# A change to a kernel

A Trainium2 kernel in raw Bass. Each change is traced through the code before it is run; then its result is given, and at the end why.

## The inputs

From the reference program:

~~~python
D_MODEL = 1024
BATCH = 1
SEQ = 256
DEPTH = 2
HEAD_DIM = 64
MIX_WIDTH = D_MODEL
FOX_HEADS = MIX_WIDTH // (4 * HEAD_DIM)
MOBA_HEADS = MIX_WIDTH // (4 * HEAD_DIM)
RWKV_HEADS = MIX_WIDTH // (2 * HEAD_DIM)
FOX_WIDTH = FOX_HEADS * HEAD_DIM
MOBA_WIDTH = MOBA_HEADS * HEAD_DIM
RWKV_WIDTH = RWKV_HEADS * HEAD_DIM
RWKV_DECAY_LORA = 64
RWKV_ICLR_LORA = 64
RWKV_GATE_LORA = 160
RWKV_GN_EPS = 64e-5
FOX_IN = 3 * FOX_WIDTH + FOX_HEADS
MOBA_IN = 3 * MOBA_WIDTH
RWKV_IN = 3 * RWKV_WIDTH + RWKV_DECAY_LORA + RWKV_ICLR_LORA + RWKV_GATE_LORA
IN_WIDTH = FOX_IN + MOBA_IN + RWKV_IN
FOX_QBLOCK = 128
MOBA_BLOCK = 256
MOBA_TOPK = 3
MOBA_QCHUNK = 32
ROPE_THETA = 500000.0
ROPE_DIM = HEAD_DIM // 4
FFN_DIM = 2816
MEM_LEN = 256
XATTN_HEADS = 4
XATTN_HEAD_DIM = 128
XATTN_WIDTH = XATTN_HEADS * XATTN_HEAD_DIM
NORM_EPS = 1e-6
CONV_WIDTH = 512
CONV_KSIZE = 3
ATTN_HEADS = 8
ATTN_WIDTH = ATTN_HEADS * HEAD_DIM
IDX_HEADS = 8
IDX_DIM = 64
INDEX_TOPK = 256
Q_BLOCK = 128
def setup_inputs(seed=0):
    out = dict(first_inputs(seed))
    for name, value in second_inputs(seed + 1).items():
        if name != "x":
            out[name + "_2"] = value
    return out
def setup_inputs(seed=0):
    import zlib
    import numpy as np
    out = dict(_drawn_inputs(seed))
    spreads = {}
    factors = {'ffn1_norm': 2.978,
     'fox_q_gain': 8.0,
     'fox_k_gain': 8.0,
     'moba_q_gain': 8.0,
     'moba_k_gain': 8.0,
     'rwkv_k_k': 4.614,
     'rwkv_ln_w': 4.202,
     'rwkv_ln_b': 3.519,
     'xattn_norm': 8.0,
     'xattn_mem_norm': 8.0,
     'xattn_q_gain': 8.0,
     'xattn_k_gain': 8.0,
     'ffn2_norm': 3.615,
     'q_norm_g_2': 29.268,
     'k_norm_g_2': 32.713,
     'norm_g_2': 2.811,
     'pool_scale_2': 8.0}
    for name, (base, spread) in spreads.items():
        noise = np.random.default_rng([zlib.crc32(name.encode()), seed]).standard_normal(out[name].shape)
        drawn = base * np.exp(spread * noise) if base else spread * noise
        out[name] = __import__('jax').numpy.asarray(drawn.astype(out[name].dtype))
    for name, factor in factors.items():
        out[name] = (out[name] * factor).astype(out[name].dtype)
    return out
~~~

## The kernel

This version passes the check below. Parts that the changes do not touch are left out, as marked.

~~~python
import numpy as np
import concourse.bass as bass
from concourse import mybir
F32 = mybir.dt.float32
F32R = mybir.dt.float32r
BF16 = mybir.dt.bfloat16
I32 = mybir.dt.int32
ACT = mybir.ActivationFunctionType
ALU = mybir.AluOpType
AX = mybir.AxisListType.X
P = 128
S = 256
NT = S // P
D = 1024
# ... lines 15 to 18 left out
ZR = 1824
# ... lines 20 to 22 left out
UNITS_FFN = 6 * NJ
# ... lines 24 to 31 left out
ZQ, ZK, ZV, ZF, ZN = 0, 512, 1024, 1536, 1540
SLOTS = ("iq", "k", "q", "v", "pu", "pg", "cc", "cx", "cb", "cg", "ag")
PV_FFN1, PV_MIX, PV_X, PV_MEM, PV_FFN2, PV_XQ, PV_XK = 0, 8, 16, 24, 32, 40, 41
PV_MUL, PV_MUK, PV_MUR, PV_MUV, PV_KA, PV_KK, PV_RK, PV_A0, PV_N = 42, 45, 49, 53, 57, 61, 65, 69, 73
PV_XG = PV_N + 19
PV_OML, PV_OMK, PV_OMR, PV_OMV, PV_OMA = (PV_N + i for i in (0, 3, 7, 11, 15))
# ... lines 38 to 82 left out
class Signal:
    def __init__(self, nc, name, values, known):
        self.sem, self.n, self.values, self.known = nc.alloc_semaphore(name), 0, values, known
    def mark(self, ins, *what):
        self.n += 1
        if self.known:
            assert self.values[what] == self.n, what
        else:
            assert what not in self.values, what
            self.values[what] = self.n
        ins.then_inc(self.sem, 1)
    def __call__(self, *what):
        return self.sem, self.values[what] if self.known else 1
    def last(self):
        return self.sem, self.n
# ... lines 98 to 103 left out
class Program:
    def __init__(self, nc, a, values, known):
        self.nc, self.a = nc, a
        s = {n: Signal(nc, n, values.setdefault(n, {}), known) for n in SIGNALS}
        self.split_hi, self.split_lo, self.unit_used = s["split_hi"], s["split_lo"], s["unit_used"]
        self.turned, self.turned_hi, self.turned_lo = s["turned"], s["turned_hi"], s["turned_lo"]
        self.squares, self.mean_square, self.rstd = s["squares"], s["mean_square"], s["rstd"]
        self.tile_done = s["tile_done"]
        self.silu, self.h_ready, self.h_turned = s["silu"], s["h_ready"], s["h_turned"]
        self.ht_hi, self.ht_lo, self.x_done = s["ht_hi"], s["ht_lo"], s["x_done"]
        self.z_act, self.z_dve, self.z_act1 = s["z_act"], s["z_dve"], s["z_act1"]
        self.rw_pe, self.rw_act, self.rw_dve, self.rw_pool = s["rw_pe"], s["rw_act"], s["rw_dve"], s["rw_pool"]
# ... lines 116 to 134 left out
        self.AHI, self.ALO = sb("a_hi", [P, 8, S], F32R), sb("a_lo", [P, 8, S], F32R)
# ... lines 136 to 142 left out
        self.PS = nc.alloc_psum_tensor("ps", [P, 8 * 512], F32)
        self.places1()
        self.places2()
    def bank(self, b, n=512, nb=1):
        return self.PS[:, b * 512:b * 512 + (n if nb == 1 else nb * 512)]
    def c(self, name):
        o, n = COFF[name]
        return self.C[:, o:o + n]
# ... lines 151 to 159 left out
    def places1(self):
        self.top = 0
        self.XN, hsg = self.mem(NT, D), self.mem(2, NT, 256)
        self.H, self.SG = hsg[:, 0], hsg[:, 1]
        xn = self.XN.rearrange("p a b -> p (a b)")
        self.rows, self.LORA, self.PV, self.Z = self.mem(R_N), self.mem(3, 512), self.mem(96), self.mem(NT, ZN)
        self.LT0, self.LT1, self.wide = self.mem(S), self.mem(S), self.top
        self.AR, self.BK = self.mem(2, 4, S), self.mem(2, 4, S)
        self.E1, self.E2, self.E3 = self.mem(4, S), self.mem(4, S), self.mem(4, S)
        self.SGW, self.AT, self.KT, self.RT = self.mem(NT, 512), self.mem(4, S), self.mem(4, S), self.mem(4, S)
        self.VT, self.KA = (xn[:, i * 1024:(i + 1) * 1024].rearrange("p (h k) -> p h k", h=4) for i in range(2))
# ... lines 171 to 176 stand in the diff
        self.XG = [xn[:, 1024 + 512 * t:1536 + 512 * t].rearrange("p (h c) -> p h c", h=8) for t in range(NT)]
        flat = lambda x: x.rearrange("p h k -> p (h k)")
        by_token = lambda x: flat(x).rearrange("p (t c) -> p t c", t=NT)
        self.VAL, self.BWE, self.KWE, self.Y, self.G = (self.SGW, by_token(self.AT), by_token(self.E1),
                                                        by_token(self.KT), by_token(self.RT))
        self.RHS, self.U = flat(self.E2)[:, 0:512], flat(self.E2)[:, 512:1024]
        self.ST, self.STW = (flat(self.E3)[:, i * 512:(i + 1) * 512].rearrange("p (h c) -> p h c", h=4)
                             for i in range(2))
# ... lines 185 to 194 left out
        turned = hsg.rearrange("p a t b -> p (a t b)")
        self.mQK = turned.rearrange("p (h k) -> p h k", h=4)
# ... lines 197 to 202 left out
        self.aPT = {(True, 0): mk[:, 2048:2560], (True, 1): mk[:, 2560:3584], (False, 0): mk[:, 3584:4096],
                    (False, 1): flat(self.E3)}
        self.asq, self.atmp = t2[:, 0:1024], t2[:, 1024:1216]
        self.CR = t2[:, 1536:2048].rearrange("p (h k) -> p h k", h=2)
        self.R = t2[:, 1280:1280 + S]
        self.MEM = self.mem(8, S)
        both = self.MEM.rearrange("p k s -> p (k s)")
# ... lines 210 to 238 left out
    def sp_program(self):
# ... lines 240 to 247 left out
        sp.wait_ge(*self.x_done(DEPTH - 1, "out", 0))
        sp.dma_start(out[:, :, 0:512], self.X[:, :, 0:512]).then_inc(self.s_out, 16)
        sp.wait_ge(*self.x_done(DEPTH - 1, "out", 1, "first tile"))
        sp.dma_start(out[:, 0, 512:D], self.X[:, 0, 512:D]).then_inc(self.s_out, 16)
        sp.wait_ge(*self.x_done(DEPTH - 1, "out", 1))
# ... lines 253 to 262 left out
    def act_split(self, n=1):
        act = self.nc.scalar
        for _ in range(n):
# ... lines 266 to 268 left out
            if u >= RING:
                act.wait_ge(*self.unit_used(u - RING))
# ... lines 271 to 281 left out
    def pe_unit(self, jobs, ahi, alo, late=(), late_at=1, midway=None, between=None):
        pe = self.nc.tensor
        u, self.n_pe = self.n_pe, self.n_pe + 1
        i = u % RING
        pe.wait_ge(*self.split_lo(u))
        for n, (out, kk, kt, t, start) in enumerate(jobs):
            if between is not None and n == len(jobs) - 1:
                between()
            if n == late_at:
                for sem, value in late:
                    pe.wait_ge(sem, value)
            w = out.shape[1]
            a_h, a_l = ahi[:, kt, t * P:(t + 1) * P], alo[:, kt, t * P:(t + 1) * P]
            hi, lo = self.whi[i][:, kk, 0:w], self.wlo[i][:, kk, 0:w]
            pe.matmul(out, a_h, hi, start=start, stop=False, skip_group_check=True)
            pe.matmul(out, a_h, lo, start=False, stop=False, skip_group_check=True)
            last = pe.matmul(out, a_l, hi, start=False, stop=True, skip_group_check=True)
            if midway is not None and n == len(jobs) // 2 - 1:
                self.tile_done.mark(last, *midway)
        self.unit_used.mark(last, u)
        return u
    def pe_unit_turned(self, n, blocks, midway=None):
        pe = self.nc.tensor
        u, self.n_pe = self.n_pe, self.n_pe + 1
        i = u % RING
        pe.wait_ge(*self.split_lo(u))
        parts = [blocks] if midway is None else [blocks[:len(blocks) // 2], blocks[len(blocks) // 2:]]
        for part in parts:
            for kk in range(2):
                kt = 2 * n + kk
                for out, c, w, first in part:
                    hi, lo = self.whi[i][:, kk, c:c + w], self.wlo[i][:, kk, c:c + w]
                    pe.matmul(out, hi, self.AHI[:, kt, :], start=first and kt == 0, stop=False, skip_group_check=True)
                    pe.matmul(out, hi, self.ALO[:, kt, :], start=False, stop=False, skip_group_check=True)
                    last = pe.matmul(out, lo, self.AHI[:, kt, :], start=False, stop=True, skip_group_check=True)
            if part is not parts[-1]:
                midway(last)
        self.unit_used.mark(last, u)
    def pe_gemm(self, banks, nk, kt0=0, width=512, key=None, first=True, late=(), units=None):
        pe = self.nc.tensor
        for u in range(nk // 2) if units is None else units:
            if key is not None:
                pe.wait_ge(*self.turned_lo(key, kt0 + 2 * u + 1))
# ... lines 325 to 328 left out
    def pe_turn(self, key, cols, banks, ready, kt0=0):
        pe = self.nc.tensor
        for k, src in enumerate(cols):
            pe.wait_ge(*ready[k * len(ready) // len(cols)])
            if k >= len(banks):
                pe.wait_ge(*self.turned_lo(key, kt0 + k - len(banks)))
# ... lines 335 to 346 left out
    def act_turn_x(self, key, banks, gain, k0, n, slot=0):
        act = self.nc.scalar
        for k in range(k0, k0 + n):
            act.wait_ge(*self.turned(key, k))
            self.turned_hi.mark(act.activation(self.AHI[:, (k + slot) % 8, :], self.bank(banks[k % 4], S), ACT.Copy,
                                               scale=gain[:, k:k + 1]), key, k)
# ... lines 353 to 379 left out
    def act_turn(self, key, n, banks, gain=None, kt0=0):
        act = self.nc.scalar
        for k in range(n):
            act.wait_ge(*self.turned(key, kt0 + k))
            self.turned_hi.mark(act.activation(self.AHI[:, kt0 + k, :], self.bank(banks[k % len(banks)], S), ACT.Copy,
                                               scale=gain[:, k:k + 1] if gain is not None else 1.0), key, kt0 + k)
# ... lines 386 to 396 left out
    def tiles(self, src, n=8, skip=0):
        return [[src[:, t, skip + k * P:skip + (k + 1) * P] for t in range(NT)] for k in range(n)]
    def rs(self, slot, t=None):
        o = 72 + 4 * slot
        return self.SM[:, o:o + NT] if t is None else self.SM[:, o + t:o + t + 1]
    def act_squares(self, key, src, junk, slot=0):
# ... lines 403 to 419 left out
    def dve_add_half(self, l, what, h, banks, scale, unit, by_tile=False):
        dve = self.nc.vector
        if not by_tile:
            dve.wait_ge(*self.unit_used(unit))
        for t in range(NT):
            x = self.X[:, t, h * 512:(h + 1) * 512]
            if by_tile:
                dve.wait_ge(*(self.unit_used(unit) if t else self.tile_done(l, what, h)))
# ... lines 428 to 431 left out
    def pe_ffn(self, l, f, ready):
        pe = self.nc.tensor
        key, banks, last = (f, l), self.TURN_BANKS[f], NJ - 1
        for u in range(4):
            pe.wait_ge(*self.turned_lo(key, 2 * u + 1))
# ... lines 437 to 476 left out
        for kk in range(2):
# ... lines 478 to 491 left out
    def act_silu(self, l, f, j):
        act, key, u0 = self.nc.scalar, (f, l), self.unit(l, f)
        act.wait_ge(*self.unit_used(u0 + (3, 7, 11)[j] if j < 3 else u0 + 6 * j - 1))
        for t in range(NT):
            self.silu.mark(act.activation(self.SG[:, t, :], self.bank((2 if j == 1 else 4) + t, 256), ACT.Silu,
                                          scale=self.rs(0, t)), key, j, t)
    def act_h_turn(self, key, j):
        act = self.nc.scalar
        for kk in range(2):
            act.wait_ge(*self.h_turned(key, j, kk))
            self.ht_hi.mark(act.activation(self.h_place(j)[0][:, kk, :], self.bank(self.h_bank(j, kk), S), ACT.Copy),
                            key, j, kk)
    def act_ffn(self, l, f, gain):
# ... lines 505 to 515 left out
        act.wait_ge(*self.rstd(key))
# ... lines 517 to 537 left out
    def dve_h_turn(self, key, j):
        dve, (hi, lo) = self.nc.vector, self.h_place(j)
        for kk in range(2):
            dve.wait_ge(*self.ht_hi(key, j, kk))
            self.ht_lo.mark(dve.tensor_tensor(lo[:, kk, :], self.bank(self.h_bank(j, kk), S), hi[:, kk, :].bitcast(F32),
                                              ALU.subtract), key, j, kk)
    def dve_ffn(self, l, f, gain):
# ... lines 545 to 555 left out
        dve.wait_ge(*self.rstd(key))
# ... lines 557 to 571 left out
        unit = self.unit(l, f) + UNITS_FFN - 3
# ... lines 573 to 576 left out
    def pe_cols(self, blk, l, g, banks, width=512, need=(), late=(), key=None):
        pe = self.nc.tensor
        for sem, value in need:
            pe.wait_ge(sem, value)
        self.pe_gemm(banks, 8, width=width, key=key, late=late)
    def act_cols(self, blk, l, g, unit, dst, col, bank, width=512, func=ACT.Copy):
        act = self.nc.scalar
        act.wait_ge(*self.unit_used(unit))
        self.z_act.mark(act.activation(dst[:, 0, col:col + width], self.bank(bank, width), func, scale=self.rs(0, 0)),
                        blk, l, g)
    def act_cols1(self, blk, l, g, unit, dst, col, bank, width=512, func=ACT.Copy):
        act = self.nc.scalar
        act.wait_ge(*self.unit_used(unit))
        self.z_act1.mark(act.activation(dst[:, 1, col:col + width], self.bank(bank, width), func, scale=self.rs(0, 1)),
                         blk, l, g)
    def dve_cols(self, blk, l, g, unit, dst, col, bank, width=512):
        dve = self.nc.vector
        dve.wait_ge(*self.unit_used(unit))
# ... lines 595 to 608 left out
        m.mark(dve.tensor_tensor(x3, x3, sm.unsqueeze(2).to_broadcast([P, nh, hd]), ALU.mult), key, "scaled")
# ... lines 610 to 634 left out
    def act_turn_plain(self, key, dst, n, b, turned, m, gain=1.0):
        act = self.nc.scalar
        act.wait_ge(*turned)
# ... lines 638 to 650 left out
    def pe_probs(self, key, nh, nkt, SB, banks, m, ma, md):
        pe = self.nc.tensor
        todo = [(h, k) for h in range(nh) for k in range(nkt)]
        for g in range(len(todo) // 4):
# ... lines 655 to 659 left out
            for n, (h, k) in enumerate(todo[4 * g:4 * g + 4]):
                ins = pe.transpose(self.bank(b)[:, n * P:(n + 1) * P], SB[:, h, k * P:(k + 1) * P], self.c("ident"))
            m.mark(ins, key, "probs", g)
    def act_probs(self, key, n, PT, banks, mp, m):
        act = self.nc.scalar
        for g in range(0, n // 4, 2):
            act.wait_ge(*mp(key, "probs", g))
            m.mark(act.activation(PT[:, g * 512:(g + 1) * 512], self.bank(banks[g % len(banks)]), ACT.Copy),
# ... lines 668 to 687 left out
    def dve_values(self, key, nh, hd, out, sm, bank, mp, m):
# ... lines 689 to 691 left out
        m.mark(dve.tensor_tensor(out.rearrange("p (h d) -> p h d", h=nh),
                                 self.bank(bank, nh * hd).rearrange("p (h d) -> p h d", h=nh),
                                 sm.unsqueeze(2).to_broadcast([P, nh, hd]), ALU.mult), key, "out")
    def act_mix_squares(self, l):
        act = self.nc.scalar
        for h in range(2):
            cols = slice(h * 512, (h + 1) * 512)
            for t in range(NT):
                act.wait_ge(*(self.x_done(l, "ffn1", h) if t or h == 0 else self.x_done(l, "ffn1", h, "first tile")))
                self.squares.mark(act.activation(self.XN[:, t, cols], self.X[:, t, cols], ACT.Square,
                                                 accum_out=self.part[:, 2 * h + t:2 * h + t + 1]), ("mix", l), h, t)
    def dve_mix_scale(self, l):
        dve, x = self.nc.vector, self.rs(0)
        dve.wait_ge(*self.squares(("mix", l), 1, 1))
        self.mean_square.mark(dve.tensor_tensor(x, self.part[:, 0:2], self.part[:, 2:4], ALU.add), ("mix", l), "sum")
        dve.wait_ge(*self.mean_square(("mix", l), "sum"))
        self.mean_square.mark(dve.tensor_scalar(x, x, 1.0 / D, EPS, ALU.mult, ALU.add), ("mix", l))
# ... lines 709 to 732 stand in the diff
        return self.PV[0:w, at + i:at + i + 1]
    def dve_rw_params(self, l):
        dve = self.nc.vector
        dve.wait_ge(self.d_par, 16 * (l + 1))
        self.xa_dve.mark(dve.tensor_tensor(self.PV[:, PV_XG:PV_XG + 1], self.PV[:, PV_XQ:PV_XQ + 1],
                                           self.PV[:, PV_XK:PV_XK + 1], ALU.mult), "gains", l)
        self.rw_dve.mark(dve.tensor_scalar(self.PV[:, PV_OML:PV_OML + 19], self.PV[:, PV_MUL:PV_MUL + 19], -1.0, 1.0,
                                           ALU.mult, ALU.add), "params", l)
# ... lines 741 to 749 stand in the diff
        act.wait_ge(*self.rw_dve("low", l, 1))
# ... lines 751 to 765 stand in the diff
        dve.wait_ge(*self.unit_used(unit))
        dve.wait_ge(*self.rw_dve(*{"k": ("a e", l), "r": ("mixed", "k", l, 3), "v": ("mixed", "r", l, 3)}[name]))
        src = self.bank(bank, nb=2).rearrange("p (h k) -> p h k", h=4)
        self.rw_dve.mark(dve.tensor_tensor(self.ZR, src, self.R.unsqueeze(1).to_broadcast([P, 4, S]), ALU.mult),
                         "scaled", name, l)
    def act_rw_mix(self, l, name, dst, om):
        act = self.nc.scalar
        act.wait_ge(*self.rw_dve("scaled", name, l))
        for i in range(4):
            self.rw_act.mark(act.activation(dst[:, i, :], self.ZR[:, i, :], ACT.Copy, scale=self.pv(om, i)),
                             "mix", name, l, i)
    def dve_rw_mix(self, l, name, dst, mu, blocks=range(4)):
        dve = self.nc.vector
        for i in blocks:
            if i % 2 == 0:
                dve.wait_ge(*self.rw_act("mix", name, l, i + 1))
            y = dst[:, i, 1:S]
            self.rw_dve.mark(dve.scalar_tensor_tensor(y, self.ZR[:, i, 0:S - 1], self.pv(mu, i), y, ALU.mult, ALU.add),
                             "mixed", name, l, i)
# ... lines 785 to 791 stand in the diff
            self.rw_pe.mark(ins, "w", l, t)
        pe.wait_ge(*self.rw_dve("low", l, 2))
        for i in range(4):
# ... lines 795 to 804 stand in the diff
            act.wait_ge(*self.rw_pe("w", l, t))
            m.mark(act.activation(self.SGW[:, t, :], self.bank(4 + t), ACT.Sigmoid), "w", l, t)
# ... lines 807 to 815 stand in the diff
        for i in range(4):
            ins = pe.matmul(self.half((4 + 2 * t, 5 + 2 * t), i), self.SGW[:, t, i * P:(i + 1) * P], self.c("cums"),
                            start=True, stop=True, skip_group_check=True)
        self.rw_pe.mark(ins, "cum", l, t)
    def act_rw_decay(self, l, t):
        act, m = self.nc.scalar, self.rw_act
        src = self.bank(4 + 2 * t, nb=2).rearrange("p (h x) -> p h x", h=4)
        ts = slice(t * P, (t + 1) * P)
        act.wait_ge(*self.rw_pe("cum", l, t))
        m.mark(act.activation(self.E1[:, :, ts], src[:, :, 0:P], ACT.Exp), "exp cum", l, t)
        m.mark(act.activation(self.E2[:, :, ts], src[:, :, 0:P], ACT.Exp, scale=-1.0), "exp -cum", l, t)
        m.mark(act.activation(self.E3[:, :, ts], src[:, :, P:2 * P], ACT.Exp), "exp before", l, t)
        if t:
            act.wait_ge(*self.rw_act("exp cum", l, 1))
            m.mark(act.activation(self.wc, self.E1.rearrange("p h (c x) -> p h c x", c=4)[:, :, :, HD - 1], ACT.Copy),
                   "whole", l)
    def act_rw_keys(self, l):
        act, m = self.nc.scalar, self.rw_act
        for i in range(4):
            act.wait_ge(*self.rw_dve("mixed", "k", l, i))
            m.mark(act.activation(self.SQ[:, i, :], self.KT[:, i, :], ACT.Square, scale=self.pv(PV_KK, i)), "square", l, i)
    def act_rw_rates(self, l):
        act, m = self.nc.scalar, self.rw_act
        for i in range(4):
            m.mark(act.activation(self.KA[:, i, :], self.AT[:, i, :], ACT.Identity, scale=self.pv(PV_KA, i),
                                  bias=self.pv(PV_OMA, i)), "rate", l, i)
    def pe_rw_length(self, l):
        pe = self.nc.tensor
        pe.wait_ge(*self.rw_act("square", l, 3))
        for i in range(4):
            ins = pe.matmul(self.half((0, 1), i), self.c("head"), self.SQ[:, i, :], start=True, stop=True,
                            skip_group_check=True)
            if i % 2:
                self.rw_pe.mark(ins, "square sum", l, i // 2)
    def dve_rw_length(self, l):
        dve = self.nc.vector
        dve.wait_ge(*self.rw_pe("square sum", l, 1))
# ... lines 853 to 856 left out
    def act_rw_length(self, l):
# ... lines 858 to 861 left out
        for hp in range(2):
            m.mark(act.activation(self.SQ[:, 2 * hp:2 * hp + 2, :], self.SQ[:, 2 * hp:2 * hp + 2, :], ACT.Exp, scale=-0.5),
# ... lines 864 to 921 left out
    def pe_rw_by_token(self, l, name, src, banks, need):
        pe = self.nc.tensor
        for sem, value in need:
            pe.wait_ge(sem, value)
# ... lines 926 to 929 left out
    def act_rw_by_token(self, l, name, dst, banks):
        act = self.nc.scalar
        for t in range(NT):
            act.wait_ge(*self.rw_pe("by token", name, l, t))
# ... lines 934 to 957 left out
    def dve_rw_products(self, l, t, part):
        dve = self.nc.vector
        mask = self.c("mask4").unsqueeze(1).to_broadcast([P, 2, 256])
        for n in part:
            h0 = (0, 1, 4, 5)[n]
            dve.wait_ge(*self.rw_pe("products", l, t, n // 2))
# ... lines 964 to 970 left out
    def pool_rw_eye(self, l):
        pool = self.nc.gpsimd
        pool.wait_ge(*self.rw_dve("scaled", "v", l))
# ... lines 974 to 976 left out
    def dve_rw_inv0(self, l, t):
        dve, m, T = self.nc.vector, self.rw_dve, self.T2[t].rearrange("p a h c -> p a (h c)")
        low = self.c("lowT0").bitcast(I32).unsqueeze(1).to_broadcast([P, 4, HD])
# ... lines 980 to 985 left out
    def pe_rw_level(self, l, lv):
# ... lines 987 to 997 left out
        for t in range(NT):
            T, X = self.T2[t], self.XG[t]
            pe.wait_ge(*self.rw_act("X", l, t, lv))
            if lv > 1:
                pe.wait_ge(*self.rw_dve("turned", l, t, lv - 1))
# ... lines 1003 to 1008 left out
    def act_rw_level(self, l, lv):
        act = self.nc.scalar
        for t in range(NT):
            act.wait_ge(*self.rw_pe("level x", l, t, lv))
            self.rw_act.mark(act.activation(self.XG[t], self.x8(t), ACT.Copy), "X", l, t, lv)
    def dve_rw_level(self, l, lv):
        dve, m = self.nc.vector, self.rw_dve
        for t in range(NT):
            T = self.T2[t].rearrange("p a h c -> p a (h c)")
            dve.wait_ge(*self.rw_pe("level", l, t, lv))
# ... lines 1019 to 1025 left out
    def pool_rw_clear(self, l):
        pool = self.nc.gpsimd
        pool.wait_ge(*self.rw_pe("by token", "b", l, 1))
        self.rw_pool.mark(pool.memset(self.ST, 0.0), "clear", l)
    def pe_rw_rhs(self, l, t, c):
        pe, m = self.nc.tensor, self.rw_pe
        co, cols = slice(c * HD, (c + 1) * HD), slice(t * P + c * HD, t * P + (c + 1) * HD)
        first = t == 0 and c == 0
# ... lines 1034 to 1090 left out
    def act_rw_chunk_rhs(self, l, t, c):
        act, co = self.nc.scalar, slice(c * HD, (c + 1) * HD)
        act.wait_ge(*self.rw_pe("rhs", l, t, c))
        self.rw_act.mark(act.activation(self.RHS[co, :], self.bank(4)[co, :], ACT.Copy), "rhs", l, t, c)
    def act_rw_chunk_u(self, l, t, c):
        act, co = self.nc.scalar, slice(c * HD, (c + 1) * HD)
        act.wait_ge(*self.rw_pe("u", l, t, c))
# ... lines 1098 to 1104 left out
    def dve_rw_chunk(self, l, t, c):
# ... lines 1106 to 1109 left out
        dve.wait_ge(*self.rw_pe("state", l, t, c))
        ps = self.bank(6, 256).rearrange("p (h d) -> p h d", h=4)
# ... lines 1112 to 1129 left out
    def act_rw_bonus_out(self, l, b):
        act = self.nc.scalar
        act.wait_ge(*self.rw_pe("bonus", l))
        self.rw_act.mark(act.activation(self.bonus2, self.bank(b, 16), ACT.Copy), "bonus", l)
    def pe_rw_gate(self, l, t, b):
        pe, W, ts = self.nc.tensor, self.LORA, slice(t * P, (t + 1) * P)
        pe.wait_ge(*self.rw_act("low in", l, 2))
        pe.matmul(self.bank(b), self.LT1[:, ts], W[:, 1, :], start=True, stop=False)
        self.rw_pe.mark(pe.matmul(self.bank(b), self.LT0[64:96, ts], W[64:96, 2, :], start=False, stop=True), "gate", l, t)
    def act_rw_gate(self, l, t, b):
        act = self.nc.scalar
        act.wait_ge(*self.rw_pe("gate", l, t))
        self.rw_act.mark(act.activation(self.G[:, t, :], self.bank(b), ACT.Copy), "gate", l, t)
    def pool_rw_out(self, l, t):
# ... lines 1144 to 1149 left out
        pool.wait_ge(*self.rw_pe("gate", l, 1))
# ... lines 1151 to 1158 left out
    def dve_rw_centre(self, l, t):
        dve, m, MU = self.nc.vector, self.rw_dve, self.MU[t]
        h3 = lambda x: x.rearrange("p (h d) -> p h d", h=8)
        dve.wait_ge(*self.rw_pe("y", l, t, 1))
# ... lines 1163 to 1177 left out
    def dve_rw_norm(self, l, t):
        dve, m, Y, ss = self.nc.vector, self.rw_dve, self.Y[:, t, :], self.var[t]
        y3 = Y.rearrange("p (h d) -> p h d", h=8)
        dve.wait_ge(*self.rw_pool(("gn rstd", l, t)))
# ... lines 1182 to 1199 left out
    def act_at_squares(self, l, q):
        act, g = self.nc.scalar, 1 if q else 2
        act.wait_ge(*self.z_act("z", l, g))
# ... lines 1203 to 1221 left out
        m.mark(dve.tensor_tensor(x4, x4, sm.unsqueeze(3).to_broadcast([P, NT, 8, HD]), ALU.mult), "scaled", l, q)
# ... lines 1223 to 1226 left out
    def dve_at_rope(self, l, q):
        dve, m = self.nc.vector, self.at_dve
        src = (ZQ if q else ZK) + 256
# ... lines 1230 to 1242 left out
    def forget(self):
# ... lines 1244 to 1276 left out
    def dve_at_tables(self, l, part):
        dve, m = self.nc.vector, self.at_dve
        f, ab = self.forget()
        if part == 0:
            fb = self.rows[:, R_FB:R_FB + 4].unsqueeze(1).to_broadcast([P, NT, 4])
            dve.wait_ge(*self.rw_act("forget", l))
# ... lines 1283 to 1297 left out
        m.mark(act.activation(ab, ab, ACT.Exp, scale=-1.0), "exp", l)
        act.wait_ge(*m.last())
        m.mark(act.activation(ab, ab, ACT.Ln, bias=1.0), "log", l)
    def vbank(self, fox, qt):
        return 7 if fox else 2 if qt else 3
    def pe_mo_turn(self, l, t):
        pe = self.nc.tensor
        if t == 0:
            pe.wait_ge(*self.at_dve("roped", l, False))
            pe.wait_ge(*self.rw_dve("kk", l, 3))
        else:
            pe.wait_ge(*self.at_act(("turn", l, False, 0)))
        for i, src in enumerate((ZQ + 256, ZQ + 384, ZK + 256, ZK + 384)):
# ... lines 1311 to 1315 left out
    def pe_at_turn(self, l, t):
        pe = self.nc.tensor
        if t == 0:
            pe.wait_ge(*self.at_dve("gained", l, False))
            for sem, value in self.z_done(l, 3):
                pe.wait_ge(sem, value)
        for i, src in enumerate((ZQ, ZK)):
# ... lines 1323 to 1369 left out
    def dve_at_scores(self, l, fox, qt):
        dve, m, key, SB = self.nc.vector, self.at_dve, self.akey(l, fox, qt), self.aSB[fox, qt]
        nk, scale = P * (qt + 1), float(HD) ** -0.5
# ... lines 1373 to 1382 left out
                m.mark(dve.tensor_scalar(dst[:, :, 0:P], ps[:, :, 0:P], scale, None, ALU.mult), key, "scaled", g)
# ... lines 1384 to 1398 left out
        before = {(True, 0): self.rw_act("exp before", l, 1), (True, 1): self.at_dve(("fox", l, 0), "out"),
                  (False, 0): self.at_dve(("moba", l, 0), "masked", 1)}
# ... lines 1401 to 1425 left out
    def act_mem(self, l, part):
        act, (k, n) = self.nc.scalar, self.MEM_PARTS[part]
        act.wait_ge(*self.kv_pool("gained", l, k + n - 2))
        act.wait_ge(*self.unit_used(self.unit(l, "z") + (27 if part else 0)))
# ... lines 1430 to 1435 left out
    def pe_kv(self, l, part, u):
        pe, n, b = self.nc.tensor, u, 2 if part else 0
        pe.wait_ge(*self.turned_lo(("mem", l), min(n, 2)))
        if u == 0 and part == 0:
            pe.wait_ge(*self.rw_dve("scaled", "v", l))
# ... lines 1441 to 1445 left out
    def act_kv(self, l, part):
        act, m, b = self.nc.scalar, self.kv_act, 2 if part else 0
        if part == 0:
            act.wait_ge(*self.rstd(("mem", 0)))
        act.wait_ge(*self.unit_used(self.unit(l, "kv") + 4 * part + 3))
# ... lines 1451 to 1462 left out
    def pe_kv_keys(self, l, t):
        pe = self.nc.tensor
        pe.wait_ge(*self.kv_dve(("k", l), "scaled"))
# ... lines 1466 to 1472 left out
    def pe_xa_scores(self, l, i):
        pe, (hp, t) = self.nc.tensor, self.PAIRS[i]
        pe.wait_ge(*(self.xa_act("q", l) if hp else self.xa_dve("q", l)))
        if i == 0:
            pe.wait_ge(*self.kv_act(("kt", l, 1)))
            pe.wait_ge(*self.turned_lo(("xa", l), 7))
# ... lines 1479 to 1517 left out
    def pe_xo(self, l, h, half, between=None):
        pe = self.nc.tensor
        pe.wait_ge(*self.turned_lo(("xo", l), half))
# ... lines 1521 to 1524 left out
    def pe_xa(self, l):
        pe = self.nc.tensor
        for n in range(4):
            pe.wait_ge(*self.turned_lo(("xa", l), 2 * n + 1))
# ... lines 1529 to 1550 left out
    def act_xa_exp(self, l, i):
        act, (hp, t) = self.nc.scalar, self.PAIRS[i]
        act.wait_ge(*self.xa_dve("shift", l, i))
        for n in range(2):
            o = 2 * i + n
            self.xa_act.mark(act.activation(self.xP[i][:, n, :], self.bank(4 + i)[:, n * S:(n + 1) * S], ACT.Exp,
                                            scale=self.xrq[:, o:o + 1], bias=self.xmx[:, o:o + 1],
# ... lines 1558 to 1567 left out
    def act_xa(self, l):
# ... lines 1569 to 1579 left out
        act.wait_ge(*self.unit_used(self.unit(l, "xq") + 3))
# ... lines 1581 to 1620 left out
    def dve_xo(self, l, hp):
        dve = self.nc.vector
        dve.wait_ge(*self.turned_hi(("xo", l), hp))
        self.turned_lo.mark(dve.tensor_tensor(self.ALO[:, 2 * hp:2 * hp + 2, :],
                                              self.bank(hp).rearrange("p (k s) -> p k s", k=2),
                                              self.AHI[:, 2 * hp:2 * hp + 2, :].bitcast(F32), ALU.subtract), ("xo", l), hp)
    def dve_xa(self, l):
# ... lines 1628 to 1634 left out
        m.mark(dve.tensor_scalar(self.xev, self.SM[:, 74:76], P * EPS / D, P * EPS * EPS, ALU.mult, ALU.add), "eps", l)
# ... lines 1636 to 1654 left out
        for h in range(2):
# ... lines 1656 to 1658 left out
            self.dve_add_half(l, "xa", h, (4 + 2 * h, 5 + 2 * h), 1.0, self.unit(l, "xo") + 2 + h)
# ... lines 1660 to 1664 left out
            self.xa_pool.mark(pool.tensor_tensor(x, x, self.minus_half[:, 0:4], ALU.pow), "power", l, hp)
        for i in range(4):
            self.pool_xa_probs(l, i)
    def unit(self, l, stage):
        first = {"ffn1": 0, "z": 66, "kv": 94, "wo_a": 102, "wo_b": 106, "xq": 110, "xo": 114, "ffn2": 118}
        return l * UNITS1 + first[stage]
    def unit2(self, l, stage):
        first = {"p": 0, "outs": 69, "w_o": 81}
# ... lines 1673 to 1684 stand in the diff
                          for t in range(NT)], self.AHI, self.ALO)
            yield
    def act_z(self, l, g):
        act = self.nc.scalar
        act.wait_ge(*self.unit_used(self.z_unit(l, g)))
        self.z_act.mark(act.activation(self.Z[:, 0, 512 * (g - 1):512 * g], self.bank(self.ZB[g][0]), ACT.Copy,
                                       scale=self.rs(0, 0)), "z", l, g)
    def dve_z(self, l, g):
        dve = self.nc.vector
        dve.wait_ge(*self.unit_used(self.z_unit(l, g)))
        self.z_dve.mark(dve.tensor_scalar(self.Z[:, 1, 512 * (g - 1):512 * g], self.bank(self.ZB[g][1]), self.rs(0, 1), None,
                                          ALU.mult), "z", l, g)
    def z_done(self, l, g):
        return [self.z_act("z", l, g), self.z_dve("z", l, g)]
    def pe_wo_a(self, l, h, u):
        pe = self.nc.tensor
        pe.wait_ge(*self.turned_lo(("wo_a", l), 2 * u + 1))
        if u == 0:
            pe.wait_ge(*(self.turned_lo(("wo_a", l), 3) if h else self.kv_act(("kt", l, 1))))
        self.pe_unit([(self.bank(2 * h + t), kk, 2 * u + kk, t, u == 0 and kk == 0) for kk in range(2) for t in range(NT)],
                     self.AHI, self.ALO)
    def pe_wo_a_turn(self, l, k0):
# ... lines 1707 to 1709 left out
        for k in range(k0, k0 + 2):
            if k >= 2:
                pe.wait_ge(*self.turned_lo(("wo_a", l), k - 2))
            for t in range(NT):
                ins = pe.transpose(self.bank(2 + k % 2)[:, t * P:(t + 1) * P], self.Z[:, t, ZQ + k * P:ZQ + (k + 1) * P],
                                   self.c("ident"))
            self.turned.mark(ins, ("wo_a", l), k)
    def pe_mix(self, l):
        pe = self.nc.tensor
        for n in range(4):
            self.pe_rw_low(l, n)
            if n < 2:
                self.pe_turn_x(("mix", l), self.TURN_BANKS["mix"], self.x_done(l, "ffn1", 1), 4 + 2 * n, 2)
# ... lines 1723 to 1731 stand in the diff
        for n in range(4):
            next(keys)
        for n in range(4):
            next(values)
        for sem, value in self.z_done(l, 2):
            pe.wait_ge(sem, value)
        self.pe_rw_cols(l, 0, (0, 1))
# ... lines 1739 to 1779 left out
        self.pe_rw_by_token(l, "b", self.E3, (5, 7), [self.rw_act("by token", "v", l, 1), self.rw_dve("b end", l)])
# ... lines 1781 to 1818 left out
        self.pe_gemm((0, 1), 4, kt0=4, key=("wo_b", l), first=False)
        self.pe_gemm((2, 3), 4, kt0=4, key=("wo_b", l), first=False, units=(0,))
        self.pe_early("xa", l, self.x_done(l, "mix", 0))
        self.pe_gemm((2, 3), 4, kt0=4, key=("wo_b", l), first=False, units=(1,))
    def act_mix(self, l):
        act = self.nc.scalar
        key, banks, gain, loaded, slot = self.early("mix", l)
        self.act_mix_squares(l)
        self.act_turn_x(key, banks, gain, 4, 2)
        self.act_split(1)
# ... lines 1829 to 1834 stand in the diff
        self.act_split(3)
        self.act_rw_lora(l)
        self.act_split(2)
        self.act_z(l, 1)
        self.act_at_squares(l, True)
        self.act_rw_decay(l, 0)
        self.act_split(1)
        self.act_rw_decay(l, 1)
# ... lines 1843 to 2056 left out
    def group(self, name):
        g = self.GROUPS.index(name)
        first = 4 * g - 3 * (g > 1)
        dst = None if name == "ik" else self.slot[name] if name in self.slot else self.mg[name[2]][name[1]]
        return self.unit2(self.layer, "p") + first, ((2 * g) % 3, (2 * g + 1) % 3), dst
    def pe_group(self, l, name, n):
        pe, g = self.nc.tensor, self.GROUPS.index(name)
        self.layer = l
        unit, banks, dst = self.group(name)
# ... lines 2066 to 2072 left out
        if g == 0:
            pe.wait_ge(*self.turned_lo(("p2", l), 2 * n + 1))
# ... lines 2075 to 2081 left out
    def pe_unit_keys(self):
# ... lines 2083 to 2086 left out
        for kt in range(8):
            h, low = hi[:, kt * 72:(kt + 1) * 72], lo[:, kt * 72:(kt + 1) * 72]
# ... lines 2089 to 2092 left out
    def act_keys(self, l):
        act = self.nc.scalar
        self.layer = l
        act.wait_ge(*self.unit_used(self.group("ik")[0]))
# ... lines 2097 to 2104 left out
    def act_keys_out(self, l):
        act = self.nc.scalar
        act.wait_ge(*self.sp_pe("ik", l))
        for t, m in enumerate((self.z_act, self.z_act1)):
            m.mark(act.activation(self.ikw[:, t, :], self.bank(3)[:, S + 72 * t:S + 72 * (t + 1)], ACT.Copy,
                                  scale=self.rs(0, t)), "p", l, "ik")
    def act_group(self, l, name):
        act = self.nc.scalar
        self.layer = l
        unit, banks, dst = self.group(name)
        func = ACT.Sigmoid if name[0] == "mg" else self.FUNCS[name] if name in self.FUNCS else ACT.Copy
        act.wait_ge(*self.unit_used(unit + 3))
# ... lines 2117 to 2152 left out
    def pe_sp_index(self, l):
        pe = self.nc.tensor
        pe.wait_ge(*self.turned_lo(("p2", l), 7))
# ... lines 2156 to 2210 left out
    def sp_rows(self, qt, h):
        nk, first = P * (qt + 1), HD * (h % 2)
        bank, slot = (4 + h % 2, h // 2) if qt == 0 else (4 + 2 * (h // 4) + h % 2, (h // 2) % 2)
        return self.bank(bank)[:, slot * nk:(slot + 1) * nk], first
    def pe_sp_scores(self, l, qt, index):
        pe = self.nc.tensor
        nk, qs = P * (qt + 1), slice(qt * P, (qt + 1) * P)
        if index:
            for sem, value in ([self.sp_act("relu", l, 0, 1)] if qt else [self.sp_act(("iqt", l, 1)),
                                                                          self.sp_act(("ikt", l))]):
                pe.wait_ge(sem, value)
# ... lines 2222 to 2240 left out
        for n, (ps, sb) in enumerate(self.sp_banks(qt)):
# ... lines 2242 to 2276 left out
        for n, (ps, sb) in enumerate(self.sp_banks(qt)):
# ... lines 2278 to 2314 left out
    def pe_branch_turn(self, l, name):
        pe, src = self.nc.tensor, self.slot["pu" if name == "pool" else "q"]
# ... lines 2317 to 2325 left out
    def act_branch_turn(self, l, name, half):
        act, (hi, lo) = self.nc.scalar, self.place(name, half)
        act.wait_ge(*self.turned((name, l), half))
# ... lines 2329 to 2332 left out
        for k in range(2):
            self.turned_hi.mark(act.activation(hi[:, k, :], self.staged(name, half)[:, k, :], ACT.Copy,
                                               scale=self.scale_of_pool(2 * half + k)), (name, l), half, k)
# ... lines 2336 to 2390 left out
    def pe_conv_turn(self, l, i):
# ... lines 2392 to 2394 left out
        pe.wait_ge(*(self.cv_act("conv turned", l, i - 1) if i else self.cv_dve("pool", l, 1)))
        self.pe_turn_plain(("conv turned", l, i), self.slot[name][:, t, :], 4, 3, self.cv_pe)
    def act_conv_turn(self, l, i):
        act, t = self.nc.scalar, i % 2
        dst = (self.ZT, self.BG)[i // 2]
        act.wait_ge(*self.cv_pe(("conv turned", l, i)))
# ... lines 2401 to 2404 left out
    def act_conv(self, l):
        act = self.nc.scalar
        act.wait_ge(*self.cv_act("conv turned", l, 1))
# ... lines 2408 to 2418 left out
    def dve_conv_out(self, l):
        dve, m = self.nc.vector, self.cv_dve
        dve.wait_ge(*self.cv_act("conv turned", l, 3))
# ... lines 2422 to 2441 left out
    def pe_out(self, l, name, h, half):
        pe, banks = self.nc.tensor, self.OUT_BANKS[name, h]
        if half == 0:
            for sem, value in {("conv", 0): [self.z_act1("p", l, ("mg", 1, 2)), self.cv_act("conv turned", l, 3)],
# ... lines 2446 to 2449 left out
                pe.wait_ge(sem, value)
        pe.wait_ge(*self.turned_lo((name, l), half))
        hi, lo = self.place(name, half)
        self.pe_unit([(self.bank(banks[t]), kk, kk, t, half == 0 and kk == 0) for t in range(NT) for kk in range(2)], hi, lo)
    def dve_merge(self, l, name, h):
# ... lines 2455 to 2457 left out
        dve.wait_ge(*self.unit_used(self.out_unit(l, name, h)))
# ... lines 2459 to 2479 left out
    def act_wo_turn(self, l, h):
        act = self.nc.scalar
        for i in range(2):
            act.wait_ge(*self.turned(("w_o", l), 2 * h + i))
# ... lines 2484 to 2494 left out
    def pe_wo(self, l, h, half, n):
        pe = self.nc.tensor
        i = 2 * half + n
        pe.wait_ge(*self.turned_lo(("w_o", l), i))
        if i == 0:
            pe.wait_ge(*(self.turned_lo(("w_o", l), 1) if h == 0 else self.merge("gated", l, 0, "attn", 1)))
# ... lines 2501 to 2507 left out
        before = (DEPTH - 1, "ffn2") if l == 0 else (l - 1, "out")
# ... lines 2509 to 2596 left out
    def act_block2(self, l):
# ... lines 2598 to 2605 left out
        act.wait_ge(*self.rstd(("p2", l)))
# ... lines 2607 to 2818 left out
    def act_load1(self, l):
        act, a = self.nc.scalar, self.a
        if l:
            act.wait_ge(*self.x_done(l - 1, "xa", 1))
            act.wait_ge(*self.turned_lo(("ffn2", l - 1), 7))
        act.dma_start(self.PV[:, 0:PV_N], a["pv1"][l]).then_inc(self.d_par, 16)
    def act_load_rows(self, l):
        act, a = self.nc.scalar, self.a
        act.dma_start(self.LORA, a["lora"][l].rearrange("k p n -> p k n")).then_inc(self.d_lora, 16)
        if l:
            act.wait_ge(*self.x_done(l - 1, "xa", 1))
# ... lines 2830 to 2832 left out
        act.dma_start(self.rows, a["rows1"][l].to_broadcast([P, R_N])).then_inc(self.d_rows, 16)
# ... lines 2834 to 2843 left out
    def act_load2(self, l):
        act, a = self.nc.scalar, self.a
        if l:
            for sem, value in (self.cv_dve("conv out", l - 1), self.cv_pe("pool", l - 1, 1),
                               self.sp_dve(("q", l - 1), "roped"), self.turned_lo(("pool", l - 1), 1)):
                act.wait_ge(sem, value)
        else:
            act.wait_ge(*self.x_done(DEPTH - 1, "xa", 1))
            act.wait_ge(*self.turned_lo(("ffn2", DEPTH - 1), 7))
        act.dma_start(self.pv2[:, 0:PW_N], a["pv2"][l]).then_inc(self.d_par2, 16)
        act.dma_start(self.rows2, a["rows2"][l].to_broadcast([P, Q_N])).then_inc(self.d_rows2, 16)
# ... lines 2855 to 2896 left out
    def pool_program(self):
# ... lines 2898 to 2907 left out
        pool.wait_ge(*self.x_done(DEPTH - 1, "xa", 1))
# ... lines 2909 to 2933 left out
    both = np.stack([w_in[:, :FFN].reshape(D, NJ, 256), w_in[:, FFN:].reshape(D, NJ, 256)], 2)
    both = both.reshape(4, 2, P, NJ, 512).transpose(3, 0, 2, 1, 4).reshape(NJ, 4, P, 1024)
# ... lines 2936 to 2940 left out
def kernel(**inputs):
# ... lines 2942 to 2945 left out
    for l in range(DEPTH):
        w = n["mix_w_in"][l]
        m0, r0 = 772, 1540
        low, none = w[:, r0 + 1536:], np.zeros((D, 512 - 292), w.dtype)
# ... lines 2950 to 2959 left out
        low = np.zeros((P, 3), mu.dtype)
# ... lines 2961 to 3011 left out
~~~

## The check

Each version is built for the chip and then run in the instruction-level simulator with its race detector on. The run must end, and the outputs must be finite and agree with the reference within bounds. A version can fail by a data race, a semaphore race, a deadlock, NaN or inf, wrong values, a read of memory that it has not written, or a refusal by the build. The simulator fills memory that was never written with NaN and refuses most reads of bytes that still belong to an earlier tile. The race detector takes semaphore waits and drains, with what follows from them, as order. Queue order serves between TensorE's matmuls and transposes, except in the row-tile case below; on another engine it does not order a compute instruction's write after an earlier compute instruction's read, whatever the distance. It also counts as data races, when nothing orders them, two engines on one PSUM bank and 32-partition quadrant, reads included; two matmuls from different row tiles of one tiling mode into one bank and quadrant; and two Pool instructions in which different Q7 cores both read or both write the same 16 partitions, the cores being counted from each operand's start partition. A wait on an engine's compute instruction covers its earlier compute instructions. Most reads of SBUF or PSUM bytes last written under another tensor's name are refused, padding included.

## Change 1, to the kernel above

~~~diff
--- before.py
+++ after.py
@@ -171,6 +171,7 @@
         self.SQ = hsg.rearrange("p a t b -> p (a t b)").rearrange("p (h k) -> p h k", h=4)
         self.LM = self.BK.rearrange("p a h k -> p (a h k)")[:, 0:3 * S].rearrange("p (i k) -> p i k", i=3)
         self.ZR = self.E2
+        self.ZL = self.E3.rearrange("p h k -> p (h k)")[:, 0:NT * 292].rearrange("p (t c) -> p t c", t=NT)
         self.MK = self.mem(NT, 8, 4, HD)
         t2 = self.mem(2048)
         self.T2 = [t2[:, 1024 * t:1024 * (t + 1)].rearrange("p (a h c) -> p a h c", a=2, h=8) for t in range(NT)]
@@ -709,24 +710,41 @@
     def pe_mix_spread(self, l):
         pe = self.nc.tensor
         pe.wait_ge(*self.rstd(("mix", l)))
-        pe.wait_ge(*self.x_done(l, "ffn1", 1))
+        pe.wait_ge(*self.turned_lo(("mix", l), 7))
         for t in range(NT):
-            ins = pe.matmul(self.bank(2)[:, t * P:(t + 1) * P], self.rs(0, t).to_broadcast([P, P]), self.c("ident"),
+            ins = pe.matmul(self.bank(4)[:, t * P:(t + 1) * P], self.rs(0, t).to_broadcast([P, P]), self.c("ident"),
                             start=True, stop=True, skip_group_check=True)
         self.rw_pe.mark(ins, "rms", l)
     def act_mix_spread(self, l):
         act = self.nc.scalar
         act.wait_ge(*self.rw_pe("rms", l))
-        self.rw_act.mark(act.activation(self.R, self.bank(2, S), ACT.Copy), "rms", l)
+        self.rw_act.mark(act.activation(self.R, self.bank(4, S), ACT.Copy), "rms", l)
     def half(self, banks, i):
         return self.bank(banks[i // 2])[:, (i % 2) * S:(i % 2 + 1) * S]
+    LOW = ((0, 96), (96, P), (224, 64))
+    def low_turned(self, i):
+        return self.bank(0)[0:96, 0:S] if i == 0 else self.bank(0)[:, S:2 * S] if i == 1 else self.bank(2)[0:64, 0:S]
     def pe_rw_low(self, l, n):
         pe = self.nc.tensor
         pe.wait_ge(*self.turned_lo(("mix", l), 2 * n + 1))
         if n == 0:
-            pe.wait_ge(*self.x_done(l, "ffn1", 1, "first tile"))
-        self.pe_unit_turned(n, [(self.bank(0)[:, S:2 * S], 96, P, True), (self.bank(0)[0:96, 0:S], 0, 96, False),
-                                (self.bank(1)[0:68, 0:S], 224, 68, True)])
+            pe.wait_ge(*self.x_done(l, "ffn1", 0))
+        self.pe_unit([(self.bank(2 * t, 292), kk, 2 * n + kk, t, n == 0 and kk == 0) for kk in range(2) for t in range(NT)],
+                     self.AHI, self.ALO)
+    def act_rw_low_out(self, l):
+        act = self.nc.scalar
+        act.wait_ge(*self.unit_used(self.unit(l, "z") + 3))
+        act.wait_ge(*self.rstd(("mix", l)))
+        for t in range(NT):
+            self.rw_act.mark(act.activation(self.ZL[:, t, :], self.bank(2 * t, 292), ACT.Copy, scale=self.rs(0, t)),
+                             "low out", l, t)
+    def pe_rw_low_turn(self, l):
+        pe = self.nc.tensor
+        pe.wait_ge(*self.rw_act("low out", l, 1))
+        for i, (c, w) in enumerate(self.LOW):
+            for t in range(NT):
+                ins = pe.transpose(self.low_turned(i)[:, t * P:(t + 1) * P], self.ZL[:, t, c:c + w], self.c("ident"))
+            self.rw_pe.mark(ins, "low turned", l, i)
     def pe_rw_cols(self, l, n, banks):
         self.pe_unit_turned(n, [(self.half(banks, i), i * P, P, i % 2 == 0) for i in range(4)])
     def pv(self, at, i, w=P):
@@ -741,9 +759,9 @@
     def act_rw_low(self, l):
         act, m, M = self.nc.scalar, self.rw_act, self.LM
         act.wait_ge(*self.rw_dve("params", l))
-        for i, w in enumerate((96, P, 68)):
-            act.wait_ge(*self.rw_dve("scaled", "low", l, i))
-            m.mark(act.activation(M[0:w, i, :], self.ZR[0:w, i, :], ACT.Copy, scale=self.pv(PV_OML, i, w)), "low", l, i)
+        for i, (c, w) in enumerate(self.LOW):
+            act.wait_ge(*self.rw_pe("low turned", l, i))
+            m.mark(act.activation(M[0:w, i, :], self.low_turned(i), ACT.Copy, scale=self.pv(PV_OML, i, w)), "low", l, i)
         act.wait_ge(*self.rw_dve("low", l, 0))
         m.mark(act.activation(self.LT0[0:64, :], M[0:64, 0, :], ACT.Tanh), "low in", l, 0)
         m.mark(act.activation(self.LT0[64:96, :], M[64:96, 0, :], ACT.Sigmoid), "low in", l, 1)
@@ -751,15 +769,10 @@
         m.mark(act.activation(self.LT1, M[:, 1, :], ACT.Sigmoid), "low in", l, 2)
     def dve_rw_low(self, l):
         dve, m, M = self.nc.vector, self.rw_dve, self.LM
-        dve.wait_ge(*self.unit_used(self.unit(l, "z") + 3))
-        dve.wait_ge(*self.rw_act("rms", l))
-        for i, w, src in ((0, 96, self.bank(0)[0:96, 0:S]), (1, P, self.bank(0)[:, S:2 * S]),
-                          (2, 68, self.bank(1)[0:68, 0:S])):
-            m.mark(dve.tensor_tensor(self.ZR[0:w, i, :], src, self.R[0:w, :], ALU.mult), "scaled", "low", l, i)
-        for i, w in enumerate((96, P, 64)):
+        for i, (c, w) in enumerate(self.LOW):
             dve.wait_ge(*self.rw_act("low", l, i))
             y = M[0:w, i, 1:S]
-            m.mark(dve.scalar_tensor_tensor(y, self.ZR[0:w, i, 0:S - 1], self.pv(PV_MUL, i, w), y, ALU.mult, ALU.add),
+            m.mark(dve.scalar_tensor_tensor(y, self.low_turned(i)[:, 0:S - 1], self.pv(PV_MUL, i, w), y, ALU.mult, ALU.add),
                    "low", l, i)
     def dve_rw_scale(self, l, name, unit, bank):
         dve = self.nc.vector
@@ -785,7 +798,7 @@
     def pe_rw_lora(self, l):
         pe, W = self.nc.tensor, self.LORA
         pe.wait_ge(self.d_lora, 16 * (l + 1))
-        pe.wait_ge(*self.turned_lo(("mix", l), 7))
+        pe.wait_ge(*self.rw_act("rms", l))
         pe.wait_ge(*self.rw_act("low in", l, 1))
         for t in range(NT):
             ins = pe.matmul(self.bank(4 + t), self.LT0[0:97, t * P:(t + 1) * P], W[0:97, 0, :], start=True, stop=True)
@@ -795,10 +808,6 @@
             ins = pe.matmul(self.half((6, 7), i), W[0:64, 2, i * P:(i + 1) * P], self.LM[0:64, 2, :], start=True, stop=True,
                             skip_group_check=True)
         self.rw_pe.mark(ins, "a", l)
-        for t in range(NT):
-            ins = pe.transpose(self.bank(1)[:, S + 4 * t:S + 4 * t + 4], self.LM[64:68, 2, t * P:(t + 1) * P],
-                               self.c("ident")[64:68, 64:68])
-        self.rw_pe.mark(ins, "forget", l)
     def act_rw_lora(self, l):
         act, m = self.nc.scalar, self.rw_act
         for t in range(NT):
@@ -807,9 +816,7 @@
         act.wait_ge(*self.rw_pe("a", l))
         for i in range(4):
             m.mark(act.activation(self.AT[:, i, :], self.half((6, 7), i), ACT.Sigmoid, bias=self.pv(PV_A0, i)), "a", l, i)
-        act.wait_ge(*self.rw_pe("forget", l))
-        m.mark(act.activation(self.Z[:, :, ZF:ZF + 4], self.bank(1)[:, S:S + 8].rearrange("p (t h) -> p t h", t=NT),
-                              ACT.Copy), "forget", l)
+        m.mark(act.activation(self.Z[:, :, ZF:ZF + 4], self.ZL[:, :, 288:292], ACT.Copy), "forget", l)
     def pe_rw_cum(self, l, t):
         pe = self.nc.tensor
         pe.wait_ge(*(self.rw_act("a", l, 3) if t else self.rw_act("w", l, 1)))
@@ -1673,12 +1680,13 @@
         return DEPTH * UNITS1 + l * UNITS2 + first[stage]
     def z_source(self, col):
         return [[self.Z[:, t, col + k * P:col + (k + 1) * P] for t in range(NT)] for k in range(4)]
-    ZB = {1: (2, 3), 2: (0, 1), 3: (2, 3)}
+    ZB = {1: (1, 3), 2: (0, 1), 3: (2, 3)}
     def z_unit(self, l, g):
         return self.unit(l, "z") + 4 * g + 3
     def pe_z(self, l, g):
         pe, banks = self.nc.tensor, self.ZB[g]
-        for sem, value in {1: [self.rw_act("rms", l)], 2: [self.rw_dve("low", l, 2), self.rw_act("forget", l)], 3: self.z_done(l, 1)}[g]:
+        for sem, value in {1: [self.x_done(l, "ffn1", 1)], 2: [self.rw_dve("low", l, 2), self.z_act("z", l, 1)],
+                           3: self.z_done(l, 1)}[g]:
             pe.wait_ge(sem, value)
         for n in range(4):
             self.pe_unit([(self.bank(banks[t]), kk, 2 * n + kk, t, n == 0 and kk == 0) for kk in range(2)
@@ -1723,9 +1731,10 @@
         self.pe_mix_spread(l)
         queries, keys, values = (self.pe_z(l, g) for g in (1, 2, 3))
         next(queries)
+        self.pe_rw_low_turn(l)
+        next(queries)
         next(queries)
         self.pe_rw_lora(l)
-        next(queries)
         next(queries)
         self.pe_rw_cum(l, 0)
         self.pe_rw_cum(l, 1)
@@ -1829,6 +1838,7 @@
         self.act_turn_x(key, banks, gain, 6, 2)
         act.wait_ge(self.s_tables, 32)
         self.act_split(2)
+        self.act_rw_low_out(l)
         self.act_mix_spread(l)
         self.act_split(1)
         self.act_rw_low(l)
~~~

### Trace

1. The diff, hunk by hunk.
 - `ZL`: 584 columns viewed inside E3, two tokens tiles of 292.
 - `pe_mix_spread` and `act_mix_spread`: bank 2 becomes bank 4, and the wait becomes `turned_lo(..., 7)`.
 - `LOW` and `low_turned`: banks 0 and 2. `pe_rw_low` now writes tokens × 292 into banks 0 and 2.
 - New `act_rw_low_out` (banks 0 and 2 to ZL) and `pe_rw_low_turn` (ZL to banks 0 and 2).
 - `act_rw_low`: reads `low_turned(i)` in PSUM instead of ZR.
 - `dve_rw_low`: the R multiply goes, and the shift reads `low_turned(i)` in PSUM.
 - `pe_rw_lora`: the wait becomes `rw_act("rms")`, and the forget transpose goes. The forget copy reads ZL.
 - `ZB[1]` becomes (1, 3), with new waits in `pe_z`.
 - `pe_mix`: the turn follows the first query unit, and lora follows the third.
 - `act_mix`: `act_rw_low_out` precedes the spread.

2. ZL in E3. Who writes it before it is read? ACT writes ZL[:, t, 0:292] for t = 0 and 1. The transposes wait on `rw_act("low out", l, 1)`, which covers t = 0 as well. The columns are 0:96, 96:224 and 224:288, with 288:292 for forget, all written. The size 2·292 = 584 lies below 1024.

3. The forget copy. It reads ZL on ACT, where queue order alone is no fence. `act_rw_low` has already passed `rw_pe("low turned", l, i)`, and PE marked that only after waiting on "low out" 1, so the write is complete. Later ACT writes E3 ("exp before"). Could that write pass the forget read? `act_at_squares(l, True)` waits on `z_act("z", l, 1)`, an ACT mark issued after the forget copy, and it comes before `act_rw_decay(l, 0)`. The order holds. Whether E3 is free of the previous layer's readers depends on left-out lines.

4. `pe_rw_low`. Jobs for n = 0: kk 0 on tiles 0 and 1 with start true in banks 0 and 2, then kk 1 without start. For n = 1..3 start is false. One group per bank with one start, so nothing clears a partial sum. Width 292 fits in 512. Unit numbering stays z+0..3. The wait is now `x_done(l, "ffn1", 0)`, which is right if half 0 sat in banks 0 and 2. The lines that give those banks are left out.

5. `act_rw_low_out`. It waits for `unit_used(z+3)` and for `rstd`, so both banks are finished. PE's next writes there are the transposes, after "low out" 1. Meanwhile `next(queries)` writes banks 1 and 3, disjoint from the reads of 0 and 2. This closes.

6. The spread in bank 4. ACT copies it after "rms", and PE lora writes bank 4 after `rw_act("rms")`. The earlier tenants are covered by `turned_lo` 7 if TURN_BANKS are 4..7 (left out).

7. `pe_rw_low_turn` against `act_rw_low`. PE writes:
 - i = 0: bank 0, partitions 0..95, columns 0..255, mark "low turned" 0.
 - i = 1: bank 0, partitions 0..127, columns 256..511, mark 1.
 - i = 2: bank 2, partitions 0..63, mark 2.

 PE waits for nothing between them. ACT, for i = 0, does `act.wait_ge(*self.rw_pe("low turned", l, 0))` and reads bank 0, partitions 0..95. Does anything put that read after PE's i = 1 writes? The nearest printed ACT waits before it are those of `act_rw_low_out` (`unit_used(z+3)` and `rstd`), "rms", a split and "params". "rms" is marked before the turn. The split waits on `unit_used(u - RING)`, and RING is left out, so this pair might be covered that way. It is a suspicion of a bank conflict, not yet certain.

8. `act_rw_low` against `dve_rw_low`, which does not depend on RING.
 - ACT i = 0 reads bank 0[0:96, 0:256] and marks `rw_act("low", l, 0)`.
 - ACT i = 1 waits only for `rw_pe("low turned", l, 1)`, then reads bank 0[:, 256:512].
 - DVE i = 0 waits only for `rw_act("low", l, 0)`, then runs `scalar_tensor_tensor(y, self.low_turned(i)[:, 0:S - 1], ...)`, a read of bank 0[0:96, 0:255].

 Is ACT i = 1 ordered with DVE i = 0? ACT's first wait on DVE's result is `act.wait_ge(*self.rw_dve("low", l, 0))`, which stands after the loop over all three i. DVE's wait names ACT i = 0, not i = 1. Neither comes first. Both read bank 0 in the quadrants of partitions 0..95. The columns are disjoint, but the Trainium skill's PSUM page states that ScalarE and VectorE on one bank × quadrant collide, reads against reads included, and that guarding must go by bank, not by address. The check counts the same. In the old `act_rw_low` and `dve_rw_low` only DVE read banks 0 and 1, into ZR, with ACT and DVE then sharing SBUF, so no such pair existed between them.

9. The remaining places. For i = 2, ACT reads bank 2 and DVE i = 2 waits for "low" 2, so that pair is ordered. DVE i = 1 reads bank 0 after ACT "low" 1, while ACT i = 2 uses bank 2: disjoint. `pe_z` g = 2 writes banks 0 and 1 after `rw_dve("low", l, 2)`, which covers the DVE reads, and after `z_act("z", l, 1)`. Bank 1's tile 0 is read by that same act_z. g = 3 uses banks 2 and 3 after z_done 1.

10. Legality and progress. DVE takes one PSUM tensor plus SBUF y, so the limit of one PSUM input holds. Transposes are fp32 from partition 0. For a deadlock: PE's turn waits on ACT's low out, which waits on unit z+3, issued earlier by PE. Lora waits on "rms" and "low in", issued by ACT before `act_split(3)`'s follower. No cycle shows in the printed lines.

11. Weighing. Step 8 is unordered on every schedule: ACT's second read and DVE's first read of bank 0 both become ready just after ACT's first read, and no semaphore relates them. Step 7 is a second, possible conflict in the same bank. Values would otherwise come out right, and nothing else printed fails earlier. The forecast is that the race detector reports a PSUM bank conflict in bank 0 around the low mix.

Verdict before the run: it fails with a data race (chance of passing: 4 in 100).

### Result

The version failed with a data race.

~~~text
PsumBankConflict: PSUM bank conflict (core 0): Activation READ(ps) and the earlier PE WRITE(ps) both use PSUM bank 0, partitions 0-31, and nothing orders them: the earlier instruction is PE instruction #934 and engine Activation is only synchronized with PE instructions through #932.
Prior Instruction I-1114 :  PE Matmult out=[dt.float32@ps_set+384:[[4096, 128], [1, 128]]] in=[dt.float32@const_tables_set:[[1994, 128], [1, 128]], dt.float32@arena_set+16880:[[30984, 128], [1, 128]]] start_tensor_calc=True stop_tensor_calc=True is_transpose=True tile_size=(128, 128) tile_position=(0, 0)  update:S[rw_pe]++1
Current Instruction I-11047 : ACT Activation wait:S[rw_pe]>=2 out=[dt.float32@arena_set+12396:[[30984, 96], [1, 256]]] in=[dt.float32@ps_set:[[4096, 96], [1, 256]], 0, dt.float32@arena_set+6733:[[30984, 96], [1, 1]], 0] func=ActivationFunctionType.Copy  update:S[rw_act]++1
~~~

## Trying a fix

Step 7 found this fault: ACT's wait for `rw_pe` 2 reaches PE #932, while #934, at column 384, is the second `i = 1` transpose into bank 0. ACT must wait for "low turned" 1; step 8's DVE read needs ACT "low" 1.

~~~diff
--- before.py
+++ after.py
@@ -761,5 +761,5 @@
         act.wait_ge(*self.rw_dve("params", l))
         for i, (c, w) in enumerate(self.LOW):
-            act.wait_ge(*self.rw_pe("low turned", l, i))
+            act.wait_ge(*self.rw_pe("low turned", l, max(i, 1)))
             m.mark(act.activation(M[0:w, i, :], self.low_turned(i), ACT.Copy, scale=self.pv(PV_OML, i, w)), "low", l, i)
         act.wait_ge(*self.rw_dve("low", l, 0))
@@ -771,5 +771,5 @@
         dve, m, M = self.nc.vector, self.rw_dve, self.LM
         for i, (c, w) in enumerate(self.LOW):
-            dve.wait_ge(*self.rw_act("low", l, i))
+            dve.wait_ge(*self.rw_act("low", l, max(i, 1)))
             y = M[0:w, i, 1:S]
             m.mark(dve.scalar_tensor_tensor(y, self.low_turned(i)[:, 0:S - 1], self.pv(PV_MUL, i, w), y, ALU.mult, ALU.add),
~~~

ACT's first read now follows every transpose into bank 0, and DVE's first read follows both ACT reads there. ACT's third read and the remaining transposes use bank 2. No wait closes a cycle: PE issues the turn without a wait between transposes, and ACT's loop waits on no DVE "low" result. The remaining risk is a conflict hidden until now, likely over E3 or the banks of the left-out feed-forward lines. Chance of passing: 84 in 100.

The patched version passed the check.

The run confirms that the two waits together clear the reported conflict and that no other fault in the check was behind it; the patched version was not run on a chip. No run had the ACT hunk without the DVE hunk, so the need for the latter rests on step 8's trace. The patch is a cure. It gives up three overlaps: ACT's block 0 with PE's block 1, DVE's block 0 with ACT's block 1, and DVE's block 0 with PE's block 1. Another place is `low_turned`, with a bank for each block; which banks are free rests on left-out lines.

## Why change 1 failed

The deciding rule goes by bank × quadrant, so disjoint columns do not help; the check and the Trainium skill's PSUM page state it. Before the change, `dve_rw_low` read its banks only after `unit_used(z + 3)`, and PE's forget transpose came after `rw_dve("low", l, 2)`. On a chip, the same page reports PSUM_COLLISION, status 1004 and mostly wrong read data when such a write and read overlap.

The trace in hindsight. Step 7 names the reported pair but leaves it open because RING is left out; the message settles it as unordered. Step 8 names a second pair that the printed waits leave unordered. It was not reported before the patch, and the patched version orders it too. Step 11 is wrong to rank step 7's pair as a second, merely possible conflict: it is the one reported. Step 9 passes over a third pair in bank 0 that the printed waits leave unordered: DVE's first read, which waited only for ACT's first read, and PE's `i = 1` transposes. The patch orders it as well. Steps 3, 4, 6 and 7 say themselves where they rest on left-out lines.

To carry over. When a change lets two engines use one PSUM bank, check that each access of the one is ordered, before or after, with each access of the other to the same bank and quadrant, two reads included, whatever their columns.
